# A change to a kernel

A Trainium2 kernel in raw Bass. Each change is traced through the code before it is run; then its result is given, and at the end why.

## The inputs

From the reference program:

~~~python
D_MODEL = 1024
BATCH = 1
SEQ = 1024
DEPTH = 2
DEC_BATCH = 8
DEC_SEQ = 1
PAST_LEN = 512
PAGE_SIZE = 128
N_A = DEPTH // 2
N_B = DEPTH - N_A
N_HEADS = 16
HEAD_DIM = D_MODEL // N_HEADS
CONV_W = 3
D_FF = -(-8 * D_MODEL // (3 * 256)) * 256
Q_BLOCK = 128
ALPHA = (2 * DEPTH) ** 0.25
BETA = (8 * DEPTH) ** -0.25
LN_EPS = 1e-5
ATTN_SCALE = HEAD_DIM ** -0.5
FORGET_BIAS = 3.0
kernel_name = "yoco_shortconv_fox_decoder_step"
_drawn_inputs = setup_inputs
def setup_inputs(seed: int = 0) -> dict:
    key = jax.random.key(seed)
    ks = jax.random.split(key, 20)
    n_pages = PAST_LEN // PAGE_SIZE
    n_used = DEC_BATCH * n_pages
    n_pool = (5 * n_used + 3) // 4
    def nrm(k, shape, s):
        return jax.random.normal(k, shape, jnp.float32) * s
    page_table = jax.random.permutation(ks[0], n_pool)[:n_used].reshape(DEC_BATCH, n_pages).astype(jnp.int32)
    d_inv = D_MODEL ** -0.5
    return {
        "x_prompt": nrm(ks[1], (BATCH, SEQ, D_MODEL), 1.0),
        "x_sample": nrm(ks[2], (DEC_BATCH, DEC_SEQ, D_MODEL), 1.0),
        "cache_k": nrm(ks[3], (n_pool, PAGE_SIZE, N_HEADS, HEAD_DIM), 1.0),
        "cache_v": nrm(ks[4], (n_pool, PAGE_SIZE, N_HEADS, HEAD_DIM), 1.0),
        "cache_logf": jax.nn.log_sigmoid(FORGET_BIAS + nrm(ks[5], (n_pool, PAGE_SIZE, N_HEADS), 1.0)),
        "state_conv": nrm(ks[6], (N_A, DEC_BATCH, CONV_W - 1, D_MODEL), 1.0),
        "page_table": page_table,
        "a_w_in": nrm(ks[7], (N_A, D_MODEL, 3 * D_MODEL), d_inv),
        "a_conv_w": nrm(ks[8], (N_A, CONV_W, D_MODEL), CONV_W ** -0.5),
        "a_w_out": nrm(ks[9], (N_A, D_MODEL, D_MODEL), BETA * d_inv),
        "b_w_q": nrm(ks[10], (N_B, D_MODEL, D_MODEL), d_inv),
        "b_w_o": nrm(ks[11], (N_B, D_MODEL, D_MODEL), BETA * d_inv),
        "kv_w": nrm(ks[12], (D_MODEL, 2 * D_MODEL), d_inv),
        "f_w": nrm(ks[13], (D_MODEL, N_HEADS), d_inv),
        "f_b": FORGET_BIAS + nrm(ks[14], (N_HEADS,), 0.1),
        "ffn_w_gu": nrm(ks[15], (DEPTH, D_MODEL, 2 * D_FF), d_inv),
        "ffn_w_down": nrm(ks[16], (DEPTH, D_FF, D_MODEL), BETA * D_FF ** -0.5),
        "ln_g": 1.0 + nrm(ks[17], (DEPTH, 2, D_MODEL), 0.02),
        "ln_b": nrm(ks[18], (DEPTH, 2, D_MODEL), 0.02),
    }
def setup_inputs(seed=0):
    import zlib
    import numpy as np
    out = dict(_drawn_inputs(seed))
    spreads = {}
    factors = {'cache_logf': 3.489}
    for name, (base, spread) in spreads.items():
        noise = np.random.default_rng([zlib.crc32(name.encode()), seed]).standard_normal(out[name].shape)
        drawn = base * np.exp(spread * noise) if base else spread * noise
        out[name] = __import__('jax').numpy.asarray(drawn.astype(out[name].dtype))
    for name, factor in factors.items():
        out[name] = (out[name] * factor).astype(out[name].dtype)
    return out
~~~

## The kernel

This version passes the check below. Parts that the changes do not touch are left out, as marked.

~~~python
from contextlib import ExitStack
import numpy as np
import concourse.bass as bass
from concourse import mybir
from concourse.alu_op_type import AluOpType as ALU
F32 = mybir.dt.float32
F32R = mybir.dt.float32r
BF16 = mybir.dt.bfloat16
I32 = mybir.dt.int32
ACT = mybir.ActivationFunctionType
AX = mybir.AxisListType.X
P = 128
D = 1024
KB = D // P
TP = 1024
NS = 8
T = TP + NS
NCH = 3
CH = T // NCH
TB = TP // P
H = 16
DH = 64
# ... lines 23 to 25 left out
PAGE = 128
PPB = 4
NPAST = PAGE * PPB
DEPTH = 2
ALPHA = float((2 * DEPTH) ** 0.25)
# ... lines 31 to 33 left out
WR = 3
WCOLS = KB * P
TC = 86
NTC = T // TC
BPC = CH // TC
DBANKS = 4
YR = 4
SCOL = 256
HIST = 2
CONV_STEPS = 8
R_STATE, R_CONV, R_G, R_B = 0, NS * HIST, NS * HIST + 3, NS * HIST + 3 + 2 * DEPTH
NROWS = R_B + 2 * DEPTH
SLOTS = {"in": 0, "out": 24, "ffn0": 32, "f": 98, "kvq": 99, "o": 123, "ffn1": 131}
UNITS = {"in": 0, "out": 24, "ffn0": 32, "f": 76, "kvq": 77, "o": 101, "ffn1": 109}
# ... lines 48 to 65 left out
def f32(ap):
    return ap.bitcast(F32)
def build(nc, a):
    ctx = ExitStack()
    with ctx:
# ... lines 71 to 73 left out
        WIDE = KB * T * 4
        X_AT = base
        XH_AT = X_AT + WIDE
        XL_AT = XH_AT + WIDE
        ZH_AT = XL_AT + WIDE
# ... lines 79 to 82 left out
        ROW = T * 4
        class Area:
            def __init__(self, at):
                self.at = at
            def put(self, name, shape, dt):
                size = int(np.prod(shape[1:])) * (2 if dt == BF16 else 4)
                t = nc.alloc_sbuf_tensor_at(name, shape, dt, offset=self.at)
                self.at += (size + 31) // 32 * 32
                return t
        x32 = Area(X_AT).put("x32", [P, KB, T], F32)
        xh = Area(XH_AT).put("xh", [P, KB, T], F32R)
        xl = Area(XL_AT).put("xl", [P, KB, T], F32R)
# ... lines 95 to 101 left out
        ident = ma.put("ident", [P, P], F32)
# ... lines 103 to 111 left out
        pt = ma.put("pt", [1, NS * PPB], I32)
# ... lines 113 to 120 left out
        pnew = ma.put("pnew", [P, KB, NS], F32)
        own = ma.put("own", [P, KB, NS], F32)
        even = ma.put("even", [P, 2], F32)
        side = ma.put("side", [P, P], F32)
# ... lines 125 to 128 left out
        qk = ma.put("qk", [P, NS, KB, 2], F32)
# ... lines 130 to 153 left out
        ua = Area(ZL_AT + 4 * ROW)
# ... lines 155 to 158 left out
        assert ua.at <= W_AT
        ka = Area(ZH_AT)
        stage = [ka.put(f"stage{i}", [P, T], F32) for i in range(3)]
# ... lines 162 to 168 stand in the diff
        assert ka.at <= Z_END
        ka.at = Z_END
        qb = ka.put("qb", [P, 2, D], F32)
        SC_AT = ka.at
        sc = ka.put("sc", [P, PPB, NS * H], F32)
        lg = ka.put("lg", [P, PPB, NS * H], F32)
        assert ka.at <= W_AT
        fa = Area(PAGES_AT)
# ... lines 177 to 181 left out
        ftok = fa.put("ftok", [P, TB + 1, H], F32)
# ... lines 183 to 198 left out
        sst = sa.put("sst", [P, NPAST + 1], F32)
        scm = sa.put("scm", [P, NPAST + 1], F32)
        slf = sa.put("slf", [P, NPAST + 1], F32)
        assert sa.at <= ZL_AT + 6 * ROW - 2 * 2 * P * 4
        pst = Area(SC_AT).put("pst", [P, PPB, NS * H], F32)
# ... lines 204 to 208 left out
        ps = ctx.enter_context(nc.psum_tensor("ps", [P, 8, 512], F32))
# ... lines 210 to 220 left out
        w_q = a["b_w_q"][0].rearrange("(k p) n -> p k n", p=P)
        w_o = a["b_w_o"][0].rearrange("(k p) n -> p k n", p=P)
        w_kv = a["kv_w"].rearrange("(k p) n -> p k n", p=P)
# ... lines 224 to 226 left out
        k_out = a["k_prompt"].rearrange("b (i p) h d -> p (b i) (h d)", p=P)
# ... lines 228 to 233 left out
        const_done = sem("const_done")
# ... lines 235 to 237 left out
        full = [sem(f"full{c}") for c in range(NCH)]
        free = [sem(f"free{c}") for c in range(NCH)]
# ... lines 240 to 254 left out
        orow_t = sem("orow_t")
        orow_a = sem("orow_a")
        orow_d = sem("orow_d")
# ... lines 258 to 264 stand in the diff
              ("khi", "klo", "sfull", "sdr", "exp", "rinv", "pnorm", "tfull", "pthi", "ptlo", "ofull", "ohalf", "odone")}
        oe_st = [sem(f"oe_st{e}") for e in range(2)]
        oe_add = [sem(f"oe_add{e}") for e in range(2)]
        sm = {k: sem(f"sm_{k}") for k in
              ("lgd", "prod", "sc", "even", "qk", "qk2", "col", "tsc", "tlg", "sst", "slf", "soft", "exp", "pn",
               "pt", "pst", "pe", "o", "osum", "done")}
        kp_in = [sem(f"kp_in{g}") for g in range(PPB)]
# ... lines 272 to 290 left out
        def _(sp):
            def load(n, off, src, freed, cols=None):
                s = off % WR
                if freed is not None:
                    done, count = freed
                    count = count if isinstance(count, int) else sp.to_reg(count)
                    apart(sp)
                    sp.wait_ge(done, count)
                dst = wraw[:, s, :].rearrange("p (k n) -> p k n", k=KB)
                if cols:
                    dst = dst[:, :, 0:cols]
                sp.dma_start(dst, src).then_inc(w_loaded[s], 16)
            def first_weights(j):
                load(j, j, w_in[:, :, (1, 2, 0)[j] * D:(1, 2, 0)[j] * D + P], None)
            def used(unit):
                return full[NCH - 1], unit - WR + 1
# ... lines 307 to 329 left out
            def load_ffn(l):
# ... lines 331 to 353 left out
                down(n, n0 + 4, FG - 1, 1, ffn_released(l, FG, 1 - WR))
            load_ffn(0)
            load(SLOTS["f"], SLOTS["f"], w_f, ffn_released(0, FG - 1, 5), cols=H)
            n0, g0 = SLOTS["kvq"], UNITS["kvq"]
            def load_page(b, g, j):
                page = sp.value_load(pt[0:1, bass.ds(b * PPB + g, 1)], min_val=0, max_val=a["cache_k"].shape[0] - 1)
                used = sp.to_reg(PPB * b + g + 1) if not isinstance(b, int) else PPB * b + g + 1
                apart(sp)
                sp.wait_ge(sm["sc"], used)
                sp.dma_start(kp[:, g, :], k_page[bass.ds(page, 1), :, :].rearrange("a p d -> (a p) d")).then_inc(kp_in[g], 16)
                sp.dma_start(lg[:, g, bass.ds(b * H, H)],
# ... lines 365 to 396 stand in the diff
                                 q_t[bass.ds(b, 1), half, e * DH:(e + 1) * DH, :].rearrange("a p t -> (a p) t")).then_inc(qk_in[e], 16)
                ksrc = k_t[bass.ds(b, 1), e * DH:(e + 1) * DH, 0:TP].rearrange("a p t -> (a p) t")
                for half in range(2):
                    sp.dma_start(kd[e][half * DH:(half + 1) * DH, :], ksrc).then_inc(qk_in[e], 16)
                sp.dma_start(ncb[e][:, :], ccum[bass.ds(2 * b + e, 1), :].to_broadcast([P, TP])).then_inc(qk_in[e], 16)
# ... lines 402 to 415 stand in the diff
            load_v(0, 1)
            def load_v_page(b, g):
                page = sp.value_load(pt[0:1, bass.ds(b * PPB + g, 1)], min_val=0, max_val=a["cache_v"].shape[0] - 1)
                used = sp.to_reg(PPB * b + g + 1)
                apart(sp)
                sp.wait_ge(sm["o"], used)
                sp.dma_start(vp[:, g % 2, :], v_page[bass.ds(page, 1), :, :].rearrange("a p d -> (a p) d")).then_inc(vp_in[g % 2], 16)
            sp.wait_ge(sm["pst"], 1)
# ... lines 424 to 461 left out
            for m in range(WR, KB):
                load(SLOTS["o"] + m, SLOTS["o"] + m, w_o[:, :, m * P:(m + 1) * P], used(UNITS["o"] + m))
            load_ffn(1)
            for i in range(TB):
# ... lines 466 to 468 left out
            sp.wait_ge(orow_a, TB + 1)
            sp.wait_ge(orow_d, TB + 1)
            sp.dma_start(a["y_sample"].rearrange("b t d -> (b t) d"), yrow[0:NS, 0, :]).then_inc(y_st[0], 16)
# ... lines 472 to 477 stand in the diff
            pool.wait_ge(const_done, 1)
            pool.affine_select(out=ident[:, :], in_=ident[:, :], compare_op=ALU.not_equal, fill=1.0, base=0,
                               pattern=[[-1, P]], channel_multiplier=1).then_inc(const_done, 1)
            pool.wait_ge(const_done, 2)
            pool.tensor_copy(identb[:, :], ident[:, :]).then_inc(const_done, 1)
            pool.memset(mask[:, :], 0.0).then_inc(const_done, 1)
            pool.wait_ge(const_done, 4)
            pool.affine_select(out=mask[:, :], in_=mask[:, :], compare_op=ALU.is_ge, fill=MASKED, base=0,
                               pattern=[[-1, P]], channel_multiplier=1).then_inc(const_done, 1)
            pool.memset(mean_w[:, :], 1.0 / P).then_inc(const_done, 1)
            pool.memset(var_w[:, :], 1.0 / D).then_inc(const_done, 1)
# ... lines 489 to 498 left out
            def low(n, off, cols=P):
                s = off % WR
                pool.wait_ge(w_hi, n + 1)
                pool.tensor_tensor(narrow(wlo[:, s, :], cols), narrow(wraw[:, s, :], cols), f32(narrow(whi[:, s, :], cols)),
                                   ALU.subtract).then_inc(w_lo, 1)
# ... lines 504 to 568 left out
            def store_k(it, j):
                ready = pool.to_reg(2 * it + j + 1) if not isinstance(it, int) else 2 * it + j + 1
                apart(pool)
                pool.wait_ge(kv["x"], ready)
                pool.dma_start(k_t[bass.ds(2 * it - KB + j, 1), :, :].rearrange("a p t -> (a p) t"), stage[1 + j][:, :]).then_inc(kv[f"x{j}dma"], 16)
            def store_v(it):
                ready = pool.to_reg(2 * it + 4) if not isinstance(it, int) else 2 * it + 4
                apart(pool)
                pool.wait_ge(kv["vtok"], ready)
                pool.dma_start(v_out[:, :, bass.ds(it * P, P)], vtok[:, :, :]).then_inc(kv["vdma"], 16)
                pool.wait_ge(kv["vl"], ready)
                pool.dma_start(v_t[bass.ds(it, 1), :, :, :].rearrange("a p e n -> p (a e n)"),
                               f32(vst[:, :, :, :, :]).rearrange("p e i s d -> p (e i s d)")).then_inc(kv["vtdma"], 16)
            def store_ktok(it, j):
                x = 2 * it + j - KB
# ... lines 584 to 590 stand in the diff
                store_v(it)
                low(n0 + 3 * (it + 1) + 1, n0 + 1)
                store_q(it, 1)
                low(n0 + 3 * (it + 1) + 2, n0 + 2)
            def keys(it, lows):
                lows(0)
                lows(1)
                store_v(it)
                store_k(it, 0)
                lows(2)
                store_k(it, 1)
                store_ktok(it, 0)
                store_ktok(it, 1)
            with pool.Fori(0, KB // 2) as it:
                queries(it)
            pool.wait_ge(kv["rowq"], 1)
            pool.dma_start(q_new, stok[:, 2, :]).then_inc(kv["rowdma"], 16)
            pool.wait_ge(kv["f"], 8)
            pool.dma_start(ccum, fr[:, 0:TP]).then_inc(kv["fdma"], 16)
            pool.wait_ge(kv["ftok"], 2)
            pool.dma_start(a["logf_prompt"].rearrange("b (i p) h -> p (b i) h", p=P), ftok[:, 0:TB, :]).then_inc(kv["fdma"], 16)
# ... lines 612 to 622 stand in the diff
                pool.wait_ge(qk_in[e], loaded)
                pool.tensor_copy(kh[e][:, :], kd[e][:, :]).then_inc(at["khi"], 1)
                pool.wait_ge(at["khi"], 2 * b + e + 1)
                pool.tensor_tensor(kl[e][:, :], kd[e][:, :], f32(kh[e][:, :]), ALU.subtract).then_inc(at["klo"], 1)
            def norm(b, st):
                j = st % STEPS
                inverted = pool.to_reg(PAIR * b + st + 1) if not isinstance(b, int) else PAIR * b + st + 1
                apart(pool)
                pool.wait_ge(at["rinv"], inverted)
                for t in range(2):
                    pool.tensor_scalar(ss[j][:, t, 0:span(st, t)], ss[j][:, t, 0:span(st, t)], ri[:, j, t:t + 1], None,
                                       ALU.mult).then_inc(at["pnorm"], 1)
            def add_halves(b, e):
                pool.wait_ge(oe_st[e], 16 * (b + 1))
# ... lines 637 to 646 stand in the diff
                for st in range(STEPS + 1, PAIR):
                    norm(b, st)
                add_halves(b, 0)
# ... lines 650 to 668 left out
        def _(act):
            def high(n, off, rel, r=None, cols=P):
                s = off % WR
                use = (n - s) // WR + 1 if isinstance(n, int) else r
                act.wait_ge(w_loaded[s], 16 * use)
                if rel is not None:
                    act.wait_ge(*rel)
                act.activation(narrow(whi[:, s, :], cols), narrow(wraw[:, s, :], cols), ACT.Copy).then_inc(w_hi, 1)
# ... lines 677 to 817 left out
            def take(g, dst, col, m, scale, done):
                for c in range(NCH):
                    act.wait_ge(full[c], g + 1)
                    act.activation(sl(dst, c), ps[:, c, 0:CH], ACT.Copy, scale=scale).then_inc(free[c], 1)
                act.wait_ge(free[NCH - 1], g + 1)
                act.activation(scol[:, col, bass.ds(m, 1), :].rearrange("p a t -> p (a t)"), dst[:, TP:T], ACT.Copy).then_inc(done, 1)
            def by_token(dst, bank, turned, copied, n):
                for half in range(2):
                    act.wait_ge(turned, n + half + 1)
                    act.activation(dst[:, 4 * half:4 * half + 4, :].rearrange("p a d -> p (a d)"),
                                   ps[:, bank + half, :], ACT.Copy).then_inc(copied, 1)
# ... lines 829 to 839 left out
            def take_k(it, j):
                x = 2 * it + j - KB
                if not (isinstance(it, int) and it == KB // 2):
                    act.wait_ge(kv[f"x{j}dma"], 16 * (it - KB // 2))
                act.wait_ge(kv["kt"], 2 * x + 2)
                take(g0 + 3 * it + 1 + j, stage[1 + j], 1, x, 1.0, kv["x"])
            def v_tokens(it):
                if not (isinstance(it, int) and it == 0):
                    act.wait_ge(kv["vdma"], 16 * it)
                    act.wait_ge(kv["vtdma"], 16 * it)
                for half in range(2):
                    act.wait_ge(kv["vt"], 2 * it + 2 + half + 1)
                    act.activation(vtok[:, 4 * half:4 * half + 4, :].rearrange("p a d -> p (a d)"),
                                   ps[:, 3 + half, :], ACT.Copy).then_inc(kv["vtok"], 1)
                    act.activation(vst[:, :, 4 * half:4 * half + 4, 0, :].rearrange("p e i d -> p i e d"),
                                   ps[:, 3 + half, :].rearrange("p (i e d) -> p i e d", i=4, e=2), ACT.Copy).then_inc(kv["vh"], 1)
            def kvq(it, keys, nxt):
                act.wait_ge(kv["vt"], 2 * it + 2)
                take(g0 + 3 * it, stage[0], 0, it, 1.0, kv["v"])
                nxt(0)
                for j in range(2):
                    if keys:
# ... lines 862 to 876 stand in the diff
            kvq(0, False, nxt_slots(0))
            with act.Fori(1, KB // 2) as it:
                kvq(it, False, nxt_slots(it))
            act.wait_ge(kv["st"], 2)
            act.activation(stok[:, 2, :], ps[0:NS, 5:7, :].rearrange("p a d -> p (a d)"), ACT.Copy).then_inc(kv["rowq"], 1)
# ... lines 882 to 896 stand in the diff
                act.activation(ss[j][:, t, 0:span(st, t)], ss[j][:, t, 0:span(st, t)], ACT.Exp, bias=nm[:, j, t:t + 1], scale=-1.0,
                               accum_out=rs[:, j, t:t + 1]).then_inc(at["exp"], 1)
            def pt_high(b, st, g):
                tg = groups(st) + g
                act.wait_ge(at["tfull"], groups(PAIR) * b + tg + 1)
                act.activation(pth[st % 2][:, 4 * P * g:4 * P * g + turned(st, g)],
                               ps[:, 4 + tg % 2, 0:turned(st, g)], ACT.Copy).then_inc(at["pthi"], 1)
            def o_take(b, st):
# ... lines 905 to 910 left out
                act.activation(oe[e][:, j * 2 * P:(j + 1) * 2 * P], ps[:, 6 + st % 2, 0:2 * P], ACT.Copy).then_inc(at["odone"], 1)
            def o_half(st):
                act.wait_ge(at["ofull"], PAIR * (KB - 1) + st + 1)
                act.activation(otmp[:, st % 2, :], ps[DH:P, 6 + st % 2, 0:2 * P], ACT.Copy).then_inc(at["ohalf"], 1)
            def step(b, st, last=False):
# ... lines 916 to 919 left out
                        exps(b, st + 2, g)
                if last and st >= 2:
# ... lines 922 to 933 stand in the diff
            for st in range(2, PAIR):
                step(KB - 1, st, True)
            o_half(PAIR - 2)
            act.wait_ge(sm["o"], NS * PPB + 2)
            act.wait_ge(sm["done"], 1)
            def o_high(m, src):
                act.activation(zh[:, m, 0:TP], src, ACT.Copy).then_inc(o_hi, 1)
                act.activation(zh[:, m, TP:T], osm[:, m, :], ACT.Copy).then_inc(o_hi, 1)
# ... lines 942 to 963 left out
        def _(dve):
# ... lines 965 to 1112 left out
            def ffn_dve(l, i):
# ... lines 1114 to 1126 left out
                def down(grp, last=False):
                    first = isinstance(grp, int) and grp == 0
# ... lines 1129 to 1173 left out
            dve.tensor_tensor(fe[:, :], fe[:, :], fr[:, :], ALU.mult).then_inc(kv["f"], 1)
            dve.wait_ge(free[NCH - 1], UNITS["f"] + 1)
# ... lines 1176 to 1179 left out
            dve.wait_ge(kv["f"], 6)
            dve.tensor_tensor(fz[:, :], fz[:, :], fe[:, :], ALU.add).then_inc(kv["f"], 1)
            dve.wait_ge(kv["f"], 7)
# ... lines 1183 to 1193 stand in the diff
                dve.wait_ge(sm["prod"], made)
                dve.tensor_reduce(sc[:, g, bass.ds(b * H, H)], kp[:, g, :].rearrange("p (h d) -> p h d", d=DH),
                                  AX, ALU.add).then_inc(sm["sc"], 1)
            def q_low(it, j):
                g, x = g0 + 3 * it + 1 + j, 2 * it + j
                for c in range(NCH):
                    w = min(CH, TP - c * CH)
                    dve.wait_ge(kv["qh"], NCH * x + c + 1)
                    dve.scalar_tensor_tensor(hl[:, 1, c * CH:c * CH + w], ps[:, c, 0:w], -QSCALE, f32(hl[:, 0, c * CH:c * CH + w]),
                                             ALU.mult, ALU.subtract).then_inc(free[c], 1)
            def v_low(it):
                for half in range(2):
                    dve.wait_ge(kv["vh"], 2 * it + half + 1)
                    for e in range(2):
                        low = dve.tensor_tensor(vst[:, e, 4 * half:4 * half + 4, 1, :],
# ... lines 1209 to 1218 stand in the diff
            with dve.Fori(0, NS // 2) as it:
                v_low(it + KB // 2)
                for j in range(2):
                    b = 2 * it + j
                    dve.wait_ge(qb_in[j], 16 * it + 16)
                    for g in range(PPB):
                        dve.wait_ge(kp_in[g], 16 * b + 16)
                        dve.tensor_tensor(kp[:, g, :], kp[:, g, :], qb[:, j, :], ALU.mult).then_inc(sm["prod"], 1)
# ... lines 1227 to 1247 stand in the diff
            dve.wait_ge(sm["slf"], 3)
            dve.tensor_tensor_scan(scm[:, :], slf[:, :], slf[:, :], 0.0, ALU.add, ALU.bypass).then_inc(sm["soft"], 1)
            dve.wait_ge(sm["soft"], 1)
            dve.wait_ge(sm["sst"], 1)
            dve.tensor_tensor(sst[:, :], sst[:, :], scm[:, :], ALU.subtract).then_inc(sm["soft"], 1)
            dve.wait_ge(sm["soft"], 2)
# ... lines 1254 to 1259 stand in the diff
            dve.tensor_scalar(sst[:, :], sst[:, :], sml[:, 3:4], None, ALU.mult).then_inc(sm["pn"], 1)
            dve.wait_ge(sm["pn"], 1)
            dve.tensor_scalar(pnew[:, :, :], own[:, :, :], sst[:, NPAST:NPAST + 1], None, ALU.mult).then_inc(sm["pn"], 1)
            dve.wait_ge(sm["pe"], 1)
            dve.tensor_tensor(onew[:, :, :].rearrange("p k b -> p (k b)"), ps[:, 7, SCOL:SCOL + KB * NS],
                              scol[:, 0, :, :].rearrange("p k b -> p (k b)"), ALU.mult).then_inc(sm["osum"], 1)
            def maxima(b, st, t):
                s = PAIR * b + st
                j = st % STEPS
                scored = 2 * s + t + 1 if isinstance(s, int) else dve.to_reg(2 * s + t + 1)
# ... lines 1270 to 1356 left out
        def _(pe):
# ... lines 1358 to 1361 left out
            def unit(n, off, g, mh, ml, ready=None):
# ... lines 1363 to 1365 left out
                for c in range(NCH):
                    if not (isinstance(g, int) and g == 0):
                        pe.wait_ge(free[c], g)
                    for k in range(KB):
                        if ready is not None:
                            ready(c, k)
                        mm = passes(ps[:, c, 0:CH], whi[:, s, k * P:(k + 1) * P], wlo[:, s, k * P:(k + 1) * P],
# ... lines 1373 to 1375 left out
            for i in range(TB + 1):
# ... lines 1377 to 1388 left out
                else:
                    for k in range(KB):
                        mm = pe.transpose(ps[:, 2 * (i % 3), k * NS:(k + 1) * NS], xsrow[:, k * P:(k + 1) * P], ident[0:NS, 0:NS])
                    mm.then_inc(in_t, 1)
            for half in range(2):
                for k in range(4):
                    mm = pe.transpose(ps[:, 6 + half, k * NROWS:(k + 1) * NROWS],
# ... lines 1396 to 1406 left out
            for half in range(2):
                for k in range(4):
                    mm = pe.transpose(ps[0:HIST + NS, 3 + half, k * P:(k + 1) * P], csave[:, 4 * half + k, :], ident[:, :])
# ... lines 1410 to 1412 left out
            def ln_pe(i):
# ... lines 1414 to 1417 left out
                for j in range(NTC):
                    if j % BPC == 0:
                        pe.wait_ge(*s.at("dsum", j // BPC + 1))
                    mm = pe.matmul(ps[0:TC, 6, j:j + 1], ln_m2[:, j * TC:(j + 1) * TC], var_w[:, :], start=True, stop=True)
# ... lines 1422 to 1426 left out
            def ffn_pe(l):
# ... lines 1428 to 1433 left out
                def down(n, off, grp, par):
# ... lines 1435 to 1438 left out
                    for m in range(KB):
                        for c in range(NCH):
                            j = m * NCH + c
                            pe.wait_ge(*s.at("sum", grp * KB * NCH + j + 1))
                            for d in range(2):
                                sd = (off + d) % WR
                                mm = passes(ps[:, 3 + j % DBANKS, 0:CH], whi[:, sd, m * P:(m + 1) * P],
# ... lines 1446 to 1469 left out
            def transposes(src, bank, done):
                for half in range(2):
                    for i in range(4):
                        mm = pe.transpose(ps[:, bank + half, i * P:(i + 1) * P],
                                          src[:, (4 * half + i) * P:(4 * half + i + 1) * P], ident[:, :])
                    mm.then_inc(done, 1)
            def sample_rows(j, bank):
                for half in range(2):
                    for k in range(4):
                        mm = pe.transpose(ps[0:NS, bank + half, k * P:(k + 1) * P], scol[:, j, 4 * half + k, :], ident[:, :])
                    mm.then_inc(kv["st"], 1)
# ... lines 1481 to 1485 left out
            def k_turned(it, j):
                pe.wait_ge(kv["x"], 2 * it + j + 1)
                if j == 1:
                    pe.wait_ge(kv["vtok"], 2 * it + 4)
                    pe.wait_ge(kv["vl"], 2 * it + 4)
                transposes(stage[1 + j], 5 - 2 * j, kv["kt"])
            with pe.Fori(0, KB // 2) as it:
                g = g0 + 3 * it
                unit(n0 + 3 * it, n0, g, xh, xl)
                unit(n0 + 3 * it + 1, n0 + 1, g + 1, xh, xl)
                v_turned(it)
                unit(n0 + 3 * it + 2, n0 + 2, g + 2, xh, xl)
            pe.wait_ge(kv["x"], KB)
            sample_rows(2, 5)
            pe.wait_ge(kv["f"], 7)
# ... lines 1501 to 1507 stand in the diff
                pe.wait_ge(kv["ktok"], 4 * it - 2 * KB + 2)
# ... lines 1509 to 1542 stand in the diff
                if j == 0 and t == 0:
                    pe.wait_ge(at["klo"], 2 * (b + st // PAIR) + e + 1)
                    pe.wait_ge(qk_in[e], 16 * 5 * (b + st // PAIR + 1))
                if not (isinstance(b, int) and b == 0 and st == 0):
# ... lines 1547 to 1549 left out
                for k0 in range(0, end, 512):
# ... lines 1551 to 1555 left out
                    mm = pe.matmul(out, q, kl[e][:, k0:k1], start=False, stop=True)
                mm.then_inc(at["sfull"], 1)
            def turn(b, st, g):
# ... lines 1559 to 1565 left out
                for n, (k, t) in enumerate(blocks):
                    mm = pe.transpose(ps[:, 4 + tg % 2, n * P:(n + 1) * P], ss[j][:, t, k * P:(k + 1) * P], ident[:, :])
                mm.then_inc(at["tfull"], 1)
            def values(b, st, g):
# ... lines 1570 to 1575 left out
                for k in (2 * g, 2 * g + 1):
# ... lines 1577 to 1580 left out
                    mm = pe.matmul(out, vhl[e][:, k, :], ptl[st % 2][:, p0:p1], start=False, stop=last)
                if g == n - 1:
                    mm.then_inc(at["ofull"], 1)
            def sample_page(b, g):
# ... lines 1585 to 1587 left out
                for k in range(KB):
                    at_col = SCOL + g * H + 2 * k
                    mm = pe.matmul(ps[:, 7, at_col:at_col + 2], vp[:, g % 2, k * P:(k + 1) * P],
                                   pst[:, g, bass.ds(H * b + 2 * k, 2)], start=True, stop=True)
                mm.then_inc(sm["o"], 1)
            def step(b, st, last=False):
                n = width(st - 1)
                for g in range(STEPS):
# ... lines 1596 to 1598 left out
                        scores(b, st + 3, g)
                    if g >= 1 and st >= 1:
                        for k in range(n * (g - 1) // 3, n * g // 3):
# ... lines 1602 to 1615 stand in the diff
                for st in range(2, PAIR + 2):
                    step(b, st)
            for st in range(2, PAIR):
# ... lines 1619 to 1621 left out
            sample_page(KB - 1, PPB - 1)
            def first_o(g):
                n = SLOTS["o"]
                s = n % WR
                pe.wait_ge(w_hi, n + 1)
                pe.wait_ge(w_lo, n + 1)
                for last in range(2):
                    for c in range(NCH):
                        if not last:
                            pe.wait_ge(free[c], g)
                        for k in range(KB - 1, KB) if last else range(KB - 1):
                            if c == 0:
                                pe.wait_ge(o_lo, k + 1)
                            mm = passes(ps[:, c, 0:CH], whi[:, s, k * P:(k + 1) * P], wlo[:, s, k * P:(k + 1) * P],
# ... lines 1636 to 1644 left out
            for i in range(TB + 1):
                rows = P if i < TB else NS
                for half in range(2):
# ... lines 1648 to 1653 left out
                    for k in range(4):
                        mm = pe.transpose(ps[0:rows, 2 * (i % 2) + half, k * P:(k + 1) * P],
# ... lines 1656 to 1686 left out
~~~

## The check

Each version is built for the chip and then run in the instruction-level simulator with its race detector on. The run must end, and the outputs must be finite and agree with the reference within bounds. A version can fail by a data race, a semaphore race, a deadlock, NaN or inf, wrong values, a read of memory that it has not written, or a refusal by the build. The simulator fills memory that was never written with NaN and refuses most reads of bytes that still belong to an earlier tile.

## Change 1, to the kernel above

~~~diff
--- before.py
+++ after.py
@@ -162,7 +162,7 @@
         vtok = ka.put("vtok", [P, TB, P], F32)
         hl = ka.put("hl", [P, 2, TP], F32R)
         vst = ka.put("vst", [P, 2, TB, 2, DH], F32R)
-        ktok = ka.put("ktok", [P, TB, P], F32)
+        ktok = [ka.put("ktok0", [P, TB, P], F32), Area(ZH_AT + 3 * ROW + TB * P * 4).put("ktok1", [P, TB, P], F32)]
         stok = ka.put("stok", [NS, 3, D], F32)
         PAGES_AT = ka.at
         kp = ka.put("kp", [P, PPB, D], F32)
@@ -258,7 +258,7 @@
         y_st = [sem(f"y_st{i}") for i in range(YR)]
         kv = {k: sem(f"kv_{k}") for k in
               ("res", "v", "x", "vt", "kt", "vtok", "ktok", "st", "rowv", "rowk", "rowq", "f", "fa", "ft", "ftok",
-               "qh", "vh", "vl", "vdma", "vtdma", "qdma", "kdma", "x0dma", "x1dma", "rowdma", "s3dma", "fdma")}
+               "qh", "vh", "vl", "vdma", "vtdma", "qdma", "k0dma", "k1dma", "x0dma", "x1dma", "rowdma", "s3dma", "fdma")}
         qk_in = [sem(f"qk_in{e}") for e in range(2)]
         v_in = [sem(f"v_in{e}") for e in range(2)]
         at = {k: sem(f"at_{k}") for k in
@@ -365,32 +365,40 @@
                              a["cache_logf"][bass.ds(page, 1), :, :].rearrange("a p h -> (a p) h")).then_inc(sm["lgd"], 16)
                 if g == 0:
                     sp.dma_start(qb[:, j, :], q_new[bass.ds(b, 1), :].to_broadcast([P, D])).then_inc(qb_in[j], 16)
-            def load_kvq(it, keys):
+            def load_kvq(it, m, keys):
                 first = isinstance(it, int) and it == 0
                 ends = ffn[0].at("down", FG * KB * NCH)
-                load(n0 + 3 * it, n0, w_kv[:, :, bass.ds(it * P + D, P)], ends if first else used(g0 + 3 * it))
-                for j in range(2):
-                    src = w_kv[:, :, bass.ds((2 * it + j - KB) * P, P)] if keys else w_q[:, :, bass.ds((2 * it + j) * P, P)]
-                    load(n0 + 3 * it + 1 + j, n0 + 1 + j, src, ends if first and j == 0 else used(g0 + 3 * it + 1 + j))
-            def load_samples(it):
-                for j in range(2):
-                    for g in range(PPB):
-                        load_page(2 * it + j - KB, g, j)
-            load_kvq(0, False)
+                freed = ends if first and m < 2 else used(g0 + 3 * it + m)
+                if m == 0:
+                    src = w_kv[:, :, bass.ds(it * P + D, P)]
+                elif keys:
+                    src = w_kv[:, :, bass.ds((2 * it + m - 1 - KB) * P, P)]
+                else:
+                    src = w_q[:, :, bass.ds((2 * it + m - 1) * P, P)]
+                load(n0 + 3 * it + m, n0 + m, src, freed)
+            def load_sample(it, j):
+                for g in range(PPB):
+                    load_page(2 * it + j - KB, g, j)
+            for m in range(3):
+                load_kvq(0, m, False)
             with sp.Fori(1, KB // 2) as it:
-                load_kvq(it, False)
-            load_kvq(KB // 2, True)
+                for m in range(3):
+                    load_kvq(it, m, False)
+            for m in range(3):
+                load_kvq(KB // 2, m, True)
             sp.wait_ge(in_loaded, 16 * 7)
             sp.wait_ge(*ln[1].at("lo", NCH * KB))
             sp.wait_ge(kv["rowdma"], 16)
             sp.wait_ge(kv["fdma"], 16 * 3)
             sp.wait_ge(sm["qk2"], 1)
             with sp.Fori(KB // 2, KB - 1) as it:
-                load_kvq(it + 1, True)
-                load_samples(it)
-            for m in range(WR):
-                load(SLOTS["o"] + m, SLOTS["o"] + m, w_o[:, :, m * P:(m + 1) * P], used(UNITS["o"] + m))
-            load_samples(KB - 1)
+                load_sample(it, 0)
+                load_kvq(it + 1, 0, True)
+                load_sample(it, 1)
+                load_kvq(it + 1, 1, True)
+                load_kvq(it + 1, 2, True)
+            load_sample(KB - 1, 0)
+            load_sample(KB - 1, 1)
             def load_qk(b, e):
                 for half in range(2):
                     sp.dma_start(f32(qa[e][half * DH:(half + 1) * DH, :]),
@@ -402,14 +410,19 @@
             def load_v(b, e):
                 sp.dma_start(f32(vhl[e][:, :, :]).rearrange("p i d -> p (i d)"),
                              v_t[bass.ds(b, 1), :, e, :].rearrange("a p n -> (a p) n")).then_inc(v_in[e], 16)
-            sp.wait_ge(full[NCH - 1], UNITS["o"])
             sp.wait_ge(kv["res"], 2 * KB)
             sp.wait_ge(kv["qdma"], 16 * KB)
-            sp.wait_ge(kv["vtdma"], 16 * KB)
-            sp.wait_ge(kv["x0dma"], 16 * (KB // 2))
-            sp.wait_ge(kv["x1dma"], 16 * (KB // 2))
+            sp.wait_ge(kv["vtdma"], 16)
+            sp.wait_ge(kv["x0dma"], 16)
+            sp.wait_ge(full[NCH - 1], UNITS["o"])
             load_qk(0, 0)
             load_v(0, 0)
+            for m in range(WR):
+                load(SLOTS["o"] + m, SLOTS["o"] + m, w_o[:, :, m * P:(m + 1) * P], used(UNITS["o"] + m))
+            sp.wait_ge(kv["vtdma"], 16 * KB)
+            for j in range(2):
+                sp.wait_ge(kv[f"x{j}dma"], 16 * (KB // 2))
+                sp.wait_ge(kv[f"k{j}dma"], 16 * (KB // 2))
             sp.wait_ge(kv["kt"], 4 + 2 * KB)
             sp.wait_ge(kv["vdma"], 16 * KB)
             load_qk(0, 1)
@@ -472,6 +485,7 @@
             for i in range(YR):
                 sp.wait_ge(y_st[i], 16 * (TB // YR + (i == 0)))
             sp.wait_ge(stored, 16 * 3)
+            sp.wait_ge(kv["s3dma"], 16 * 2)
         @block.gpsimd
         def _(pool):
             pool.memset(ident[:, :], 0.0).then_inc(const_done, 1)
@@ -584,7 +598,7 @@
                 ready = pool.to_reg(2 * x + 4) if not isinstance(it, int) else 2 * x + 4
                 apart(pool)
                 pool.wait_ge(kv["ktok"], ready)
-                pool.dma_start(k_out[:, :, bass.ds(x * P, P)], ktok[:, :, :]).then_inc(kv["kdma"], 16)
+                pool.dma_start(k_out[:, :, bass.ds(x * P, P)], ktok[j][:, :, :]).then_inc(kv[f"k{j}dma"], 16)
             def queries(it):
                 low(n0 + 3 * (it + 1), n0)
                 store_q(it, 0)
@@ -612,11 +626,14 @@
             pool.dma_start(a["logf_sample"].rearrange("b t h -> (b t) h"), ftok[0:NS, TB, :]).then_inc(kv["fdma"], 16)
             with pool.Fori(KB // 2, KB - 1) as it:
                 keys(it, lambda j: low(n0 + 3 * (it + 1) + j, n0 + j))
-            keys(KB - 1, lambda j: low(SLOTS["o"] + j, SLOTS["o"] + j))
-            for k in ("rowv", "rowk"):
-                pool.wait_ge(kv[k], 1)
-            pool.dma_start(a["v_sample"].rearrange("b t h d -> b (t h d)"), stok[:, 0, :]).then_inc(kv["s3dma"], 16)
-            pool.dma_start(a["k_sample"].rearrange("b t h d -> b (t h d)"), stok[:, 1, :]).then_inc(kv["s3dma"], 16)
+            store_v(KB - 1)
+            store_k(KB - 1, 0)
+            store_k(KB - 1, 1)
+            def sample_rows_out():
+                for k in ("rowv", "rowk"):
+                    pool.wait_ge(kv[k], 1)
+                pool.dma_start(a["v_sample"].rearrange("b t h d -> b (t h d)"), stok[:, 0, :]).then_inc(kv["s3dma"], 16)
+                pool.dma_start(a["k_sample"].rearrange("b t h d -> b (t h d)"), stok[:, 1, :]).then_inc(kv["s3dma"], 16)
             def k_split(b, e):
                 loaded = pool.to_reg(16 * 5 * (b + 1)) if not isinstance(b, int) else 16 * 5 * (b + 1)
                 apart(pool)
@@ -637,10 +654,15 @@
                 pool.dma_start(o_t[bass.ds(b, 1), e * DH:(e + 1) * DH, :].rearrange("a p t -> (a p) t"),
                                oe[e][DH:P, :], accum_op=ALU.add).then_inc(oe_add[e], 16)
             k_split(0, 0)
+            store_ktok(KB - 1, 0)
+            store_ktok(KB - 1, 1)
             norm(0, 0)
+            sample_rows_out()
             k_split(0, 1)
             for st in range(1, STEPS):
                 norm(0, st)
+            for m in range(WR):
+                low(SLOTS["o"] + m, SLOTS["o"] + m)
             with pool.Fori(0, KB - 1) as b:
                 norm(b, STEPS)
                 k_split(b + 1, 0)
@@ -862,15 +884,20 @@
                         take_k(it, j)
                     else:
                         take_q(it, j)
-                    nxt(1 + j)
                     if j == 0:
                         v_tokens(it)
+                        nxt(1)
                 for j in range(2):
                     if keys:
-                        x = 2 * it + j - KB
-                        if not (isinstance(x, int) and x == 0):
-                            act.wait_ge(kv["kdma"], 16 * x)
-                        by_token(ktok, 5 - 2 * j, kv["kt"], kv["ktok"], 2 * x + 4)
+                        k_tokens(it, j)
+                nxt(2)
+            def k_tokens(it, j):
+                x = 2 * it + j - KB
+                if isinstance(it, int) and it == KB // 2:
+                    act.wait_ge(kv["qdma"], 16 * KB)
+                else:
+                    act.wait_ge(kv[f"k{j}dma"], 16 * (it - KB // 2))
+                by_token(ktok[j], 5 - 2 * j, kv["kt"], kv["ktok"], 2 * x + 4)
             def nxt_slots(it):
                 g = g0 + 3 * it
                 return lambda j: high(n0 + 3 * (it + 1) + j, n0 + j, (full[2], g + j + 1), r=use_of(n0, 3, it + 1, j))
@@ -882,15 +909,19 @@
             kvq(KB // 2, True, nxt_slots(KB // 2))
             with act.Fori(KB // 2 + 1, KB - 1) as it:
                 kvq(it, True, nxt_slots(it))
-            kvq(KB - 1, True, nxt_slots(KB - 1))
+            act.wait_ge(kv["vt"], 2 * KB)
+            take(g0 + 3 * (KB - 1), stage[0], 0, KB - 1, 1.0, kv["v"])
+            take_k(KB - 1, 0)
+            v_tokens(KB - 1)
+            take_k(KB - 1, 1)
+            act.wait_ge(sm["tsc"], 1)
+            act.activation(sst[:, 0:NPAST], ps[:, 7, :], ACT.Copy).then_inc(sm["sst"], 1)
+            for j in range(2):
+                k_tokens(KB - 1, j)
             act.wait_ge(kv["st"], 4)
-            act.activation(stok[:, 0, :], ps[0:NS, 5:7, :].rearrange("p a d -> p (a d)"), ACT.Copy).then_inc(kv["rowv"], 1)
-            act.wait_ge(sm["tsc"], 1)
-            act.activation(sst[:, 0:NPAST], ps[:, 4, :], ACT.Copy).then_inc(sm["sst"], 1)
+            act.activation(stok[:, 0, :], ps[0:NS, 1:3, :].rearrange("p a d -> p (a d)"), ACT.Copy).then_inc(kv["rowv"], 1)
             act.wait_ge(sm["soft"], 4)
             act.activation(sst[:, :], sst[:, :], ACT.Exp, bias=sml[:, 1:2], accum_out=sml[:, 2:3]).then_inc(sm["exp"], 1)
-            act.wait_ge(sm["pt"], 1)
-            act.activation(pst[:, :, :].rearrange("p a q -> p (a q)"), ps[:, 6, :], ACT.Copy).then_inc(sm["pst"], 1)
             def exps(b, st, t):
                 j = st % STEPS
                 act.wait_ge(at["sdr"], 2 * (PAIR * b + st) + t + 1)
@@ -922,12 +953,18 @@
                     o_half(st - 2)
                 elif st >= 2:
                     o_take(b, st - 2)
+            act.wait_ge(sm["pt"], 1)
+            act.activation(pst[:, :, :].rearrange("p a q -> p (a q)"), ps[:, 6, :], ACT.Copy).then_inc(sm["pst"], 1)
             for st in range(2):
                 for t in range(2):
                     exps(0, st, t)
-            act.wait_ge(kv["s3dma"], 16 * 2)
+            act.wait_ge(kv["vtdma"], 16 * KB)
+            for j in range(2):
+                act.wait_ge(kv[f"k{j}dma"], 16 * (KB // 2))
             for st in range(2):
                 step(0, st)
+            for m in range(WR):
+                high(SLOTS["o"] + m, SLOTS["o"] + m, None)
             with act.Fori(0, KB - 1) as b:
                 for st in range(2, PAIR + 2):
                     step(b, st)
@@ -1183,11 +1220,12 @@
             dve.tensor_tensor_scan(fr[:, 0:TP], fz[:, 0:TP], fz[:, 0:TP], 0.0, ALU.add, ALU.bypass).then_inc(kv["f"], 1)
             dve.tensor_tensor(flast[:, :, :], ident[0:H, 0:H].unsqueeze(1).to_broadcast([H, NS, H]),
                               fz[:, TP:T].unsqueeze(2).to_broadcast([H, NS, H]), ALU.mult).then_inc(sm["qk2"], 1)
-            for m in range(KB):
-                dve.tensor_scalar(x32[:, m, :], f32(xh[:, m, :]), ALPHA, None, ALU.mult).then_inc(kv["res"], 1)
-                dve.wait_ge(kv["res"], 2 * m + 1)
-                dve.scalar_tensor_tensor(x32[:, m, :], f32(xl[:, m, :]), ALPHA, x32[:, m, :], ALU.mult, ALU.add).then_inc(kv["res"], 1)
             g0 = UNITS["kvq"]
+            def residual(it):
+                for m in (2 * it, 2 * it + 1):
+                    dve.tensor_scalar(x32[:, m, :], f32(xh[:, m, :]), ALPHA, None, ALU.mult).then_inc(kv["res"], 1)
+                    dve.wait_ge(kv["res"], 2 * m + 1)
+                    dve.scalar_tensor_tensor(x32[:, m, :], f32(xl[:, m, :]), ALPHA, x32[:, m, :], ALU.mult, ALU.add).then_inc(kv["res"], 1)
             def score(b, g):
                 made = dve.to_reg(PPB * b + g + 1)
                 apart(dve)
@@ -1209,10 +1247,17 @@
                                                 ps[:, 3 + half, :].rearrange("p (i e d) -> p e i d", i=4, e=2)[:, e],
                                                 f32(vst[:, e, 4 * half:4 * half + 4, 0, :]), ALU.subtract)
                     low.then_inc(kv["vl"], 1)
-            with dve.Fori(0, KB // 2) as it:
+            dve.wait_ge(const_done, 11)
+            dve.memset(qk[:, :, :, :], 0.0).then_inc(sm["qk"], 1)
+            dve.tensor_reduce(even[:, :], ident[:, :].rearrange("p (j t) -> p t j", t=2), AX, ALU.add).then_inc(sm["even"], 1)
+            dve.wait_ge(sm["even"], 1)
+            dve.tensor_copy(side[:, :].rearrange("p (t d) -> p t d", t=2), even[:, :].unsqueeze(2).to_broadcast([P, 2, DH])).then_inc(sm["even"], 1)
+            dve.wait_ge(sm["qk"], 1)
+            for it in range(KB // 2):
                 q_low(it, 0)
                 v_low(it)
                 q_low(it, 1)
+                residual(it)
             dve.wait_ge(kv["ft"], 1)
             dve.tensor_copy(ftok[:, 0:TB, :].rearrange("p a h -> p (a h)"), ps[:, 7, 0:TB * H]).then_inc(kv["ftok"], 1)
             dve.tensor_copy(ftok[0:NS, TB, :], ps[0:NS, 7, TB * H:(TB + 1) * H]).then_inc(kv["ftok"], 1)
@@ -1227,21 +1272,13 @@
                         if g >= 1:
                             score(b, g - 1)
                     score(b, PPB - 1)
-            dve.wait_ge(const_done, 11)
-            dve.memset(qk[:, :, :, :], 0.0).then_inc(sm["qk"], 1)
-            dve.tensor_reduce(even[:, :], ident[:, :].rearrange("p (j t) -> p t j", t=2), AX, ALU.add).then_inc(sm["even"], 1)
-            dve.wait_ge(sm["even"], 1)
-            dve.tensor_copy(side[:, :].rearrange("p (t d) -> p t d", t=2), even[:, :].unsqueeze(2).to_broadcast([P, 2, DH])).then_inc(sm["even"], 1)
-            dve.wait_ge(sm["qk"], 1)
             dve.wait_ge(kv["x"], 2 * KB)
             for t in range(2):
                 rows = slice(t * DH, (t + 1) * DH)
                 dve.tensor_tensor(qk[rows, :, :, t].rearrange("p b k -> p k b"), scol[rows, 1, :, :], scol[rows, 2, :, :],
                                   ALU.mult).then_inc(sm["qk2"], 1)
-            dve.wait_ge(kv["st"], 6)
-            dve.tensor_copy(stok[:, 1, :], ps[0:NS, 3:5, :].rearrange("p a d -> p (a d)")).then_inc(kv["rowk"], 1)
             dve.wait_ge(sm["tlg"], 1)
-            dve.tensor_copy(slf[:, 0:NPAST], ps[:, 5, :]).then_inc(sm["slf"], 1)
+            dve.tensor_copy(slf[:, 0:NPAST], ps[:, 0, :]).then_inc(sm["slf"], 1)
             dve.wait_ge(sm["col"], 2)
             dve.tensor_copy(slf[:, NPAST:NPAST + 1], ps[:, 7, SCOL + 1:SCOL + 2]).then_inc(sm["slf"], 1)
             dve.tensor_copy(sst[:, NPAST:NPAST + 1], ps[:, 7, SCOL:SCOL + 1]).then_inc(sm["slf"], 1)
@@ -1254,6 +1291,8 @@
             dve.tensor_reduce(sml[:, 0:1], sst[:, :], AX, ALU.max).then_inc(sm["soft"], 1)
             dve.wait_ge(sm["soft"], 3)
             dve.tensor_scalar(sml[:, 1:2], sml[:, 0:1], -1.0, None, ALU.mult).then_inc(sm["soft"], 1)
+            dve.wait_ge(kv["st"], 6)
+            dve.tensor_copy(stok[:, 1, :], ps[0:NS, 5:7, :].rearrange("p a d -> p (a d)")).then_inc(kv["rowk"], 1)
             dve.wait_ge(sm["exp"], 1)
             dve.reciprocal(sml[:, 3:4], sml[:, 2:3]).then_inc(sm["soft"], 1)
             dve.wait_ge(sm["soft"], 5)
@@ -1501,7 +1540,7 @@
             for i in range(TB):
                 pe.transpose(ps[:, 7, i * H:(i + 1) * H], fz[:, i * P:(i + 1) * P], ident[0:H, 0:H])
             pe.transpose(ps[0:NS, 7, TB * H:(TB + 1) * H], fz[:, TP:T], ident[0:H, 0:H]).then_inc(kv["ft"], 1)
-            with pe.Fori(KB // 2, KB) as it:
+            def keys(it):
                 g = g0 + 3 * it
                 unit(n0 + 3 * it, n0, g, xh, xl)
                 unit(n0 + 3 * it + 1, n0 + 1, g + 1, xh, xl)
@@ -1509,34 +1548,42 @@
                 v_turned(it)
                 unit(n0 + 3 * it + 2, n0 + 2, g + 2, xh, xl)
                 pe.wait_ge(kv["rowq"], 1)
+            with pe.Fori(KB // 2, KB - 1) as it:
+                keys(it)
                 for j in range(2):
                     k_turned(it, j)
-            pe.wait_ge(kv["ktok"], 2 * KB)
-            sample_rows(0, 5)
-            pe.wait_ge(kv["ktok"], 2 * KB + 2)
-            sample_rows(1, 3)
-            pe.wait_ge(kv["rowv"], 1)
-            pe.wait_ge(kv["rowk"], 1)
+            keys(KB - 1)
+            k_turned(KB - 1, 0)
+            pe.wait_ge(kv["ftok"], 2)
             pe.wait_ge(sm["sc"], NS * PPB + PPB)
             for g in range(PPB):
-                mm = pe.transpose(ps[:, 4, g * P:(g + 1) * P], sc[:, g, :], ident[:, :])
+                mm = pe.transpose(ps[:, 7, g * P:(g + 1) * P], sc[:, g, :], ident[:, :])
             mm.then_inc(sm["tsc"], 1)
+            k_turned(KB - 1, 1)
+            for c in range(NCH):
+                pe.wait_ge(free[c], UNITS["o"])
             pe.wait_ge(sm["lgd"], 16 * NS * PPB)
             for g in range(PPB):
-                mm = pe.transpose(ps[:, 5, g * P:(g + 1) * P], lg[:, g, :], ident[:, :])
+                mm = pe.transpose(ps[:, 0, g * P:(g + 1) * P], lg[:, g, :], ident[:, :])
             mm.then_inc(sm["tlg"], 1)
+            pe.wait_ge(sm["sst"], 1)
             pe.wait_ge(sm["qk2"], 3)
             pe.matmul(ps[:, 7, SCOL:SCOL + 1], qk[:, :, :, :].rearrange("p b k t -> p (b k t)"), one[:, 0:1],
                       start=True, stop=True).then_inc(sm["col"], 1)
             pe.matmul(ps[:, 7, SCOL + 1:SCOL + 2], flast[:, :, :].rearrange("p b h -> p (b h)"), one[0:H, 0:1],
                       start=True, stop=True).then_inc(sm["col"], 1)
-            pe.wait_ge(sm["pn"], 1)
-            for g in range(PPB):
-                mm = pe.transpose(ps[:, 6, g * P:(g + 1) * P], sst[:, g * P:(g + 1) * P], ident[:, :])
-            mm.then_inc(sm["pt"], 1)
-            pe.wait_ge(sm["pn"], 2)
-            pe.matmul(ps[:, 7, SCOL:SCOL + KB * NS], side[:, :], pnew[:, :, :].rearrange("p k b -> p (k b)"),
-                      start=True, stop=True).then_inc(sm["pe"], 1)
+            sample_rows(0, 1)
+            pe.wait_ge(kv["ktok"], 2 * KB)
+            sample_rows(1, 5)
+            def sample_weights():
+                pe.wait_ge(sm["pn"], 1)
+                pe.wait_ge(kv["rowk"], 1)
+                for g in range(PPB):
+                    mm = pe.transpose(ps[:, 6, g * P:(g + 1) * P], sst[:, g * P:(g + 1) * P], ident[:, :])
+                mm.then_inc(sm["pt"], 1)
+                pe.wait_ge(sm["pn"], 2)
+                pe.matmul(ps[:, 7, SCOL:SCOL + KB * NS], side[:, :], pnew[:, :, :].rearrange("p k b -> p (k b)"),
+                          start=True, stop=True).then_inc(sm["pe"], 1)
             def scores(b, st, t):
                 s = PAIR * b + st
                 e, j = st // STEPS % 2, st % STEPS
@@ -1602,14 +1649,15 @@
                             values(b, st - 1, k)
                 if st >= 2 and st % 2 == 0:
                     sample_page(b, st // 2 - 1)
-            for c in range(NCH):
-                pe.wait_ge(free[c], UNITS["o"])
-            pe.wait_ge(kv["ftok"], 2)
-            pe.wait_ge(sm["sst"], 1)
-            pe.wait_ge(sm["pst"], 1)
+            pe.wait_ge(sm["slf"], 1)
+            pe.wait_ge(kv["rowv"], 1)
             for st in range(3):
                 for t in range(2):
                     scores(0, st, t)
+                if st == 0:
+                    sample_weights()
+            pe.wait_ge(sm["pst"], 1)
+            pe.wait_ge(kv["ktok"], 2 * KB + 2)
             for st in range(2):
                 step(0, st)
             with pe.Fori(0, KB - 1) as b:
~~~

### Trace

1. Hunks in order.
 - `ktok` becomes two tiles; `ktok1` sits at `ZH_AT + 3 * ROW + TB * P * 4`.
 - `kdma` splits into `k0dma` and `k1dma`.
 - SP: weight and page loads are interleaved. `load_qk(0, 0)` and `load_v(0, 0)` wait for `vtdma` 16 and `x0dma` 16, the rest later. The first `w_o` loads move behind them, and `s3dma` is waited at the end.
 - Pool: `store_ktok` uses `ktok[j]`; the tail is reordered, and `low` of `SLOTS["o"]` follows `norm`.
 - ACT: `nxt` is reordered, `k_tokens` is new, the last trip is peeled, `sst` is read from bank 7, `rowv` from banks 1-2, the `s3dma` wait gives way to `vtdma`/`k{j}dma`, and `high` of the o slots moves.
 - DVE: `residual` enters an unrolled loop, the `qk`/`even`/`side` setup moves up, `slf` reads bank 0, and `rowk` reads banks 5-6.
 - PE: last trip peeled, `tsc` to bank 7, `tlg` to bank 0, sample rows to banks 1 and 5, `sample_weights` after `scores(0, 0)`.

2. `ktok1` address. ROW is 4128 bytes, a multiple of 32. Three stages take 12384 bytes and `vtok` takes 4096, so `ktok1` covers exactly `hl[:, 0, :]` (4096 of 8192 bytes). Is `hl` still being read? The first `k_tokens(4, j)` waits `kv["qdma"], 16 * KB`, which is 128, that is all eight `store_q`. `q_low` reads of `hl` precede those stores. Later trips wait `16 * (it - KB // 2)` on their own semaphore: it=5 gives 16, it=7 gives 48, each the previous store of that tile. Closed.

3. Counts on `kt` and `ktok`. `by_token(..., 2 * x + 4)` waits `kt` up to 2x+6, so x=7 gives 20, agreeing with SP's `4 + 2 * KB`. `store_ktok` waits 2x+4, so `ktok` ends at 18 and reaches 16 after x=6. Thus `sample_rows(1, 5)` behind `ktok >= 16` finds banks 5-6 already copied from `k_turned(7, 0)`, and the step loop's wait of 18 covers banks 3-4.

4. Deadlock in the interleaved loads, trip it=5. `load_sample(5, 0)` is b=2 and needs b=1 scored, from the DVE trip whose `v_low(4)` is long fed. `load_kvq(6, 0)` needs unit g done. `load_sample(5, 1)` is b=3 and needs b=2 scored, behind `v_low(5)`, hence ACT's `v_tokens(5)`. ACT before that runs `nxt(0)`, needing only `load_kvq(6, 0)`, already issued. `nxt(1)` now comes after `v_tokens`, so SP gets past `load_sample(5, 1)` before ACT needs slot 1. `nxt(2)` follows `k_tokens`, whose stores of the previous trip Pool issued after its `lows(2)`. No cycle.

5. Last trip. ACT takes v, k0, v tokens, k1, then waits `tsc`. PE runs `k_turned(7, 0)` (needs x 15), waits `sc >= 36`, which needs b=6 and 7, loaded by `load_sample(KB - 1, *)` without `w_o` loads ahead. `tsc` then fires; `k_turned(7, 1)` follows without needing ACT's `sst`. Not circular.

6. PSUM. Bank 7 for `tsc`: `ftok >= 2` says DVE has read it. `col` matmuls into bank 7 wait `sst`, ACT's read. Bank 0 for `tlg`: `free[c] >= 101` for all c. Banks 1-2 for `sample_rows(0, 1)`: the same waits. Before scores reuse them, PE waits `slf >= 1` (bank 0 read) and `rowv` (banks 1-2 read; ACT is strict FIFO by the Trainium skill's PSUM page, so its bank 3-4 copies are behind it too). Bank 6 in `sample_weights` waits `rowk`, the DVE read of banks 5-6; PE later waits `pst`. Bank 7 in `pe` follows `pn`, after all `slf` copies.

7. Pool tail. `k_split(0, 0)` waits `qk_in[0] >= 80`; SP's `load_qk(0, 0)` does not wait on the last `store_ktok`, so Pool gets through. SP then waits `k{j}dma >= 64`, four stores per j, the last of them issued right after that split. `low(SLOTS["o"])` waits `w_hi`, which ACT raises after `step(0, 1)`; that step runs `exps(0, 3)`, which feeds Pool's `norm(0, 3)` if STEPS is 4. Pool does not need the o slots sooner.

8. `high(..., None)`: does PE still read `whi`? ACT's `take_k(7, 1)` waited `full[2] >= 101`, so units 98 to 100 are done. `w_loaded` use is 42 for n=123. Closed.

9. Early loads. `load_qk(0, 0)` reads `k_t` row 0, stored by x=0, and `load_v(0, 0)` reads `v_t[0]`. Could `vtdma >= 16` be met by mixed stores? The Trainium skill's DMA page warns of two DMAs sharing one semaphore. `v_tokens` waits `vtdma, 16 * it` before refilling `vst`, so store it+1 is issued only after store it landed; `take_k` does so for `x0dma`. Closed. The destinations of the e=0 tiles stand in left-out lines.

10. DVE. `residual` covers m = 0..7 over four trips, and SP waits `res >= 16`. `qk`, `even` and `side` are written before their readers, with their waits moved along. `sst` columns 0..511 by ACT and column 512 by DVE are disjoint; the subtraction waits for `sst` and `slf`.

11. The removed ACT wait `kv["s3dma"], 16 * 2`. `sample_rows_out` is issued after `norm(0, 0)`, so its reads of `stok` can overlap ACT's `pt_high` writes to `pth`. Does `pth` share bytes with `stok`? `stok` lies at ZH_AT + 36960 to 49248. The placement of `pth`, `ptl` and `oe` is left out. The replacement waits cover `vst`, `ktok0` and `ktok1`, not `stok`. An overlap would be a race; the printed lines do not show one. The new end wait of 32 still makes the stores land.

12. Forecast: banks, counts and queue order close. The riskiest new accesses are ACT's `pth` writes beside the `s3dma` reads, undecided by print; the riskiest that closes is `ktok1` over `hl`, closed by `act.wait_ge(kv["qdma"], 16 * KB)`. A pass is expected, with a data race over `stok` as the main alternative.

Verdict before the run: it passes the check (chance of passing: 63 in 100).

### Result

The version passed the check.

## Why change 1 passed

A near version deadlocked:

~~~text
DeadlockException: Deadlock detected!
simulate(): machine quiescent with 8 timeline(s) still parked — deadlock:
  Core 0: ACT waits for SP, SP waits for DVE, DVE waits for ACT.
  The program has branches, so an instruction said to be still to come may never run.
  Core 0: ACT is stuck at I-2981 (EventSemaphore, just before kernel.py:698): w_loaded1 (Sem111) is 608 and must be >= 624. SP I-738 (DMACopy, kernel.py:302) would add 16, but comes 39 instructions after I-14329, where SP is stuck; 9 more instructions would add to it.
[cut]
~~~

From that version to this one:

~~~diff
--- before.py
+++ after.py
@@ -886,6 +886,6 @@
                         take_q(it, j)
                     if j == 0:
+                        v_tokens(it)
                         nxt(1)
-                        v_tokens(it)
                 for j in range(2):
                     if keys:
~~~

One place easily broken is the loop of three queues in the key trips. SP issues `load_sample(it, 1)` before `load_kvq(it + 1, 1, True)`. Its page loads wait on `sm["sc"]`, which the DVE raises only after `v_low(it)`. That in turn waits for `kv["vh"]`, raised by ACT in `v_tokens(it)`. ACT's `nxt(1)` waits for exactly the weights that `load_kvq(it + 1, 1, True)` brings. Printing `v_tokens(it)` before `nxt(1)` keeps this acyclic.

The near version has the two lines swapped, and the message is that cycle: "ACT waits for SP, SP waits for DVE, DVE waits for ACT". Its count fixes the trip. `w_loaded1` must reach 624 = 16 * 39, and use 39 of slot 1 is n = 115 = 99 + 3 * 5 + 1, so ACT stands in `nxt(1)` of it = 4. Likely SP is then at page b = 1, g = 0, waiting for `sc` >= 5. That is `score(0, 0)`, behind `v_low(4)`, which needs `vh` >= 9 from the `v_tokens(4)` that ACT has not reached.

The deciding rule comes from the code, confirmed by the message: in-order queues must not wait round a ring. The same wait ring on a chip was not run.

The trace in hindsight. The forecast was right. Step 4 decided it: it followed `load_sample(5, 1)` to b = 3, to `v_low(5)`, to `v_tokens(5)`, and noted that `nxt(1)` comes after. The near version dies on that ring one trip earlier, at it = 4. 

Step 2 rested partly on `store_q`, and step 9 on the e = 0 tiles, both in left-out lines; step 7 assumed STEPS is 4. Step 11 left open whether `pth` shares bytes with `stok`. The pass settles for the simulator that no unordered overlap was reported there; the chip was not run.

To carry over. When loads that wait on compute are interleaved into a weight queue, follow each engine's program order round the ring: work that the queue's wait depends on must precede that engine's own wait for weights that stand behind that wait in the queue.
